# A change to a kernel

A Trainium2 kernel in raw Bass. Each change is traced through the code before it is run; then its result is given, and at the end why.

## The inputs

From the reference program:

~~~python
D_MODEL = 1024
BATCH = 1
SEQ = 256
DEPTH = 2
DEC_BATCH = 8
DEC_SEQ = 4
PAST_LEN = 1024
PAGE_SIZE = 128
N_EVEN = (DEPTH + 1) // 2
N_ODD = DEPTH // 2
H_A = 8
D_A = 64
Q_BLOCK = 128
MIX_A = H_A * D_A
H_B = 4
DK_B = 128
DV_B = 128
CONV_W = 4
DELTA_CHUNK = 64
CONV_DIM = H_B * (2 * DK_B + DV_B)
MIX_B = H_B * DV_B
MIX_EVEN = MIX_A + MIX_B
EVEN_WIDTHS = (MIX_A, MIX_A, MIX_A, H_A, CONV_DIM, H_B, H_B, MIX_B)
EVEN_PROJ = MIX_A * 3 + H_A + CONV_DIM + 2 * H_B + MIX_B
D_C = 2 * D_MODEL
H_C = 8
GD_C = D_C // H_C
CHUNK_C = 128
N_GROUPS = 4
EXPERTS_PER_GROUP = 8
N_EXPERTS = N_GROUPS * EXPERTS_PER_GROUP
TOP_K_INNER = 2
D_EXPERT = 256
EPS = 1e-6
kernel_name = 'fox_deltanet_gmlp_hmoe_step'
~~~

The reference program's inputs, by name, type and shape:

~~~text
x_prompt: float32 [1, 256, 1024]
x_sample: float32 [8, 4, 1024]
cache_k: float32 [1, 80, 128, 8, 64]
cache_v: float32 [1, 80, 128, 8, 64]
cache_logf: float32 [1, 80, 128, 8]
state_delta: float32 [1, 8, 4, 128, 128]
state_conv: float32 [1, 8, 3, 1536]
page_table: int32 [8, 8]
norm_mix: float32 [2, 1024]
norm_ffn: float32 [2, 1024]
norm_final: float32 [1024]
w_in_even: float32 [1, 1024, 3600]
w_out_even: float32 [1, 1024, 1024]
fox_forget_bias: float32 [1, 8]
dn_conv_w: float32 [1, 4, 1536]
dn_a_log: float32 [1, 4]
dn_dt_bias: float32 [1, 4]
dn_norm_w: float32 [1, 128]
w_in_odd: float32 [1, 1024, 4096]
gm_ln_w: float32 [1, 2048]
gm_ln_b: float32 [1, 2048]
gm_spatial_w: float32 [1, 8, 128, 128]
gm_spatial_b: float32 [1, 8, 128]
w_out_odd: float32 [1, 2048, 1024]
moe_router_group: float32 [2, 1024, 4]
moe_router_expert: float32 [2, 1024, 32]
moe_w_gate: float32 [2, 32, 1024, 256]
moe_w_up: float32 [2, 32, 1024, 256]
moe_w_down: float32 [2, 32, 256, 1024]
~~~

## The kernel

This version passes the check below. Parts that the changes do not touch are left out, as marked.

~~~python
from contextlib import ExitStack
import concourse.bass as bass
from concourse import mybir
F32 = mybir.dt.float32
I32 = mybir.dt.int32
ALU = mybir.AluOpType
ACT = mybir.ActivationFunctionType
AX = mybir.AxisListType
P = 128
D = 1024
KD = D // P
TP, NB, QS = 256, 8, 4
TS = NB * QS
# ... lines 14 to 17 left out
NPAIR = HA // 2
# ... lines 19 to 21 left out
NCT = 12
# ... lines 23 to 27 left out
DE = 256
FT = DE // P
EC = 32
CS = 2 * EC
QE = P // EC
ECODE = 512
NOWHERE = 1.0e6
QC = D // 4
ROUNDS = (TP + TS) // EC
NQ = NE // QE
# ... lines 38 to 44 stand in the diff
X_EXPERT = QE * X_TURN + QE - 1
SWAPPABLE = QE * X_TURN
# ... lines 47 to 58 stand in the diff
  x_new ws_loaded ws_ps ws_done   gm_v_ps gm_v gm_u_ps gm_u gm_sum gm_sq
 gm_m_ps gm_m gm_t_ps gm_t gm_o_ps rl_ps rl_sb rt_e4x rt_exp2 rt_oh rank_ps flag_ready meta_rdy
 p_rdy p_chain pw_rdy spb_ps spb_act spb_dve g_ps xgd xga gu_ps silu act t_ps at_ev dn_ps y_ev o_ps xadd
# ... lines 62 to 65 left out
def build(nc, t):
    ctx = ExitStack()
    with ctx:
        def sb(name, shape, dt=F32):
            return ctx.enter_context(nc.sbuf_tensor(name, shape, dt))
        s = Named({n: ctx.enter_context(nc.semaphore(n)) for n in SEMS})
        s_w = [ctx.enter_context(nc.semaphore(f"w_slot{i}")) for i in range(RSLOTS)]
        s_k = [ctx.enter_context(nc.semaphore(f"k_slot{i}")) for i in range(4)]
        s_v = [ctx.enter_context(nc.semaphore(f"v_quad{i}")) for i in range(2)]
        ps = ctx.enter_context(nc.psum_tensor("ps", [P, 8, 512], F32))
        x = sb("x", [P, 3, D])
        htok = sb("htok", [P, 3, D])
        hT = sb("hT", [P, KD, T])
        arena = sb("arena", [P, RSLOTS * UNIT + 5240])
        ring = arena[:, 0:RSLOTS * UNIT].rearrange("p (s n) -> p s n", s=RSLOTS)
        work = arena[:, SLOTS * UNIT:]
# ... lines 82 to 88 stand in the diff
        bsel = sb("bsel", [P, NB])
        code = sb("code", [P, QE * EC])
        pcode = sb("pcode", [P, NQ])
        turn_of = sb("turn_of", [P, NQ])
        esr = sb("esr", [P, NE])
        osel = sb("osel", [P, EC + 1])
        fold = sb("fold", [P, 16])
# ... lines 96 to 110 stand in the diff
            return sm[:, i:i + n]
        ss, rms, rr, epsb = col(0, 15), col(15, 15), col(30, 15), col(45)
        biasrow, alog, expa, fz = col(46, 16), col(62, 4), col(66, 4), col(70, 48)
# ... lines 114 to 132 left out
        def wk(off, *dims):
# ... lines 134 to 136 left out
            a = work[:, off:off + n]
# ... lines 138 to 206 left out
        M = (RSLOTS - SLOTS) * UNIT
# ... lines 208 to 211 left out
        av = wk(M + 3072, 2, DE)
# ... lines 213 to 218 left out
        xgT = [xgf[:, 0:KD * (P + EC)].rearrange("p (k c) -> p k c", k=KD),
               xgf[:, KD * (P + EC):].rearrange("p (k c) -> p k c", k=KD)]
        nfw = ring[:, 12, 0:D]
        lvf = lvl[:, :, :].rearrange("p a b -> p (a b)")
        pl = lvf[:, 0:3 * (P + EC)].rearrange("p (t c) -> p t c", t=3)
        hot_code, hot_x = lvf[:, 480:512], lvf[:, 512:608].rearrange("p (t c) -> p t c", t=3)
# ... lines 225 to 232 stand in the diff
        fl = cnt[:, 36:37]
        hx = cnt[:, 37:38]
# ... lines 235 to 258 left out
        def kview(u):
            return ring[:, u % SLOTS, :].rearrange("p (k c) -> p k c", k=KD)
# ... lines 261 to 267 left out
        SEQ = [("unit", u) for u in range(MOE_UNITS)]
        in_slot = [[w for p, w in enumerate(SEQ) if p % RSLOTS == sl] for sl in range(RSLOTS)]
        def place(what):
            sl = SEQ.index(what) % RSLOTS
            return sl, in_slot[sl].index(what)
        def moe_slot(r, u):
            return place(("unit", u))[0] if isinstance(r, int) else u % MSLOTS
# ... lines 275 to 283 left out
        def wait_first(eng, layer, what):
            sl, i = place(what)
            eng.wait_ge(s_w[sl], 16 * (slot_loads(sl, layer) + i + 1))
        def wait_moe(eng, layer, r, u):
            if isinstance(r, int):
                wait_first(eng, layer, ("unit", u))
            else:
                sl = u % MSLOTS
                eng.wait_ge(s_w[sl], 16 * (slot_loads(sl, layer) + len(in_slot[sl]) - RL + u // MSLOTS + 1) + r * (16 * RL))
# ... lines 293 to 310 left out
        def x_bank(k):
            return (5, 6, 7, 0)[k % 4]
        def rms_no(n):
            return (0, 3, 4, 5, 6)[n]
        def rows_no(n):
            return (0, 3, None, 6, 9)[n]
        V_ORDER = [(0, 0), (0, 1), (1, 0), (1, 1), "s0", (2, 0), (2, 1), (3, 0), (3, 1), "s1"]
        U_ORDER = [(0, 0), (0, 1), (1, 0), (1, 1), "s0", (2, 0), (2, 1), "s1", (3, 0), (3, 1)]
        NPROJ = len(V_ORDER)
        def v_no(ev):
            return V_ORDER.index(ev) + 1
        def u_no(ev):
            return U_ORDER.index(ev) + 1
# ... lines 324 to 354 left out
        def _(sp):
            for i, (r0, n) in enumerate(TOK):
                src = t["x_prompt"][0, r0:r0 + n, :] if i < 2 else t["x_sample"].rearrange("b q d -> (b q) d")
                sp.dma_start(x[0:n, i, :], src).then_inc(s.x_loaded, 16)
# ... lines 359 to 367 left out
            for dst, src in small:
                sp.dma_start(dst, src).then_inc(s.small_loaded, 16)
            def load(sl, src):
                sp.dma_start(ring[:, sl, :].rearrange("p (a b) -> p a b", a=src.shape[1]) if len(src.shape) == 3
                             else ring[:, sl, :], src).then_inc(s_w[sl], 16)
# ... lines 373 to 379 left out
            def odd_used(j):
                if j < 8:
                    sp.wait_ge(s.gm_v_ps, v_no("s0" if j < 4 else "s1"))
                elif j < 16:
                    sp.wait_ge(s.gm_u_ps, u_no("s0" if j < 12 else "s1" if j < 14 else (3, 1)))
# ... lines 385 to 397 left out
            def down_half(layer, u, which, hf):
                sl, cs = moe_slot(0, u), slice(512 * hf, 512 * (hf + 1))
                sp.dma_start(ring[:, sl, :].rearrange("p (c d) -> p c d", c=FT)[:, :, cs],
                             WD[layer, bass.ds(which, 1)].rearrange("e (p c) d -> p (e c) d", p=P)[:, :, cs])\
                    .then_inc(s.wd_half if hf else s_w[sl], 16)
# ... lines 403 to 411 left out
            def round_free(layer, r, u):
                q, j = u // MSLOTS, u % MSLOTS
# ... lines 414 to 417 left out
            def first_loads(layer):
                for u in range(RSLOTS, MOE_UNITS):
                    if u == MSLOTS * X_TURN:
                        sp.wait_ge(s.flag_ready, layer + 1)
                    which = None
                    if u >= MSLOTS * X_TURN:
# ... lines 424 to 429 left out
                for u in range(MOE_UNITS - QE, MOE_UNITS):
                    down_half(layer, u, sp.value_load(perm[0:1, place_of(u):place_of(u) + 1], min_val=0, max_val=NE - 1), 1)
            def odd_load(j):
                load(oslot(j), odd_src[j])
            def odd_first(r):
                sp.wait_ge(s.gu_ps, past(0, r, NQ, NQ))
                for j in (0, 1, 6, 7):
                    odd_load(j)
                sp.wait_ge(s.dn_ps, past(0, r, NQ, NQ))
                for j in range(2, 6):
                    odd_load(j)
            def final_weights(r):
                sp.wait_ge(s.gu_ps, past(1, r, NQ, NQ))
                sp.dma_start(nfw, t["norm_final"].rearrange("(o d) -> o d", o=1).partition_broadcast(P))\
                    .then_inc(s.ws_loaded, 16)
            for u in range(SLOTS):
# ... lines 446 to 452 left out
            assert len(rest) == REST
            for dst, src in rest:
                sp.dma_start(dst, src).then_inc(s.rest_loaded, 16)
# ... lines 456 to 462 stand in the diff
                n = (4 * (t // NPAGE) + bl) * NPAGE + t % NPAGE
                return sp.value_load(ptab[0:1, n:n + 1], min_val=0, max_val=ck.shape[0] - 1)
            def k_batch(t):
                if t == 2:
                    sp.wait_ge(s.conv_raw, NCT)
# ... lines 468 to 470 left out
                elif t > 3:
                    sp.wait_ge(s.kt_ps, 4 * (t - 4) + 4)
                for bl in range(4):
                    page = pages[t, bl] if (t, bl) in pages else page_no(t, bl)
                    sp.dma_start(kbuf[t % 4][bl:P:4].rearrange("p j c -> p (j c)"), ck[bass.ds(page, 1)]
# ... lines 476 to 482 left out
            sp.wait_ge(s.vpage_free, 64)
            for u in range(14, EVEN_UNITS):
                load(u % SLOTS, even_src[u])
            sp.wait_ge(s.sa_o, 6)
            sp.wait_ge(s.pa_o, HA)
            sp.dma_start(S0[:, :, :], t["state_delta"][0].rearrange("b h k v -> k (b h) v")).then_inc(s.s0_loaded, 16)
            for layer in range(2):
# ... lines 490 to 511 left out
                with sp.Else():
                    for sl in range(MSLOTS):
                        wait_first(sp, layer, in_slot[sl][-1])
                        sp.sem_inc(s_w[sl], 16 * (ROUNDS - 1) * RL)
# ... lines 516 to 524 left out
            for j, i in enumerate(ROWS_FIRST):
                r0, m = TOK[i]
                sp.wait_ge(s.h_ready, rows_no(4) + j + 1)
                dst = t["y_prompt"][0, r0:r0 + m, :] if i < 2 else t["y_sample"].rearrange("b q d -> (b q) d")
                sp.dma_start(dst, htok[0:m, i, :]).then_inc(s.out_misc, 16)
# ... lines 530 to 532 left out
        def _(pool):
# ... lines 534 to 536 left out
                n[0] += 1
                ins.then_inc(s.pool_chain, 1)
                pool.wait_ge(s.pool_chain, n[0])
# ... lines 540 to 546 stand in the diff
            ch(nc.gpsimd.memset(cum[:, :], 1.0))
            sel(ut, [[1, P]], 0, -1)
            ch(nc.gpsimd.memset(osel[:, :], 0.0))
# ... lines 550 to 574 left out
            ch(nc.gpsimd.iota(code[:, :].rearrange("p (e c) -> p e c", e=QE), pattern=[[ECODE, QE], [1, EC]], base=0,
                              channel_multiplier=0, allow_small_or_imprecise_dtypes=True))
            for j in range(QE):
                ch(nc.gpsimd.iota(pcode[EC * j:EC * (j + 1), :], pattern=[[QE * ECODE, NQ]], base=ECODE * j,
# ... lines 579 to 581 left out
            ch(nc.gpsimd.iota(esr[:, :], pattern=[[ECODE, NE]], base=-1, channel_multiplier=0,
                              allow_small_or_imprecise_dtypes=True))
            nc.gpsimd.iota(rev[:, :], pattern=[[-1, NE]], base=NE, channel_multiplier=0,
# ... lines 585 to 591 stand in the diff
                    for pg in range(NPAGE):
# ... lines 593 to 599 stand in the diff
                                        bc(nw[:, 2 * l + 1, :].rearrange("p (k o) -> p k o", o=1), [P, KD, NG + NE]),
                                        ALU.mult).then_inc(s.pool_chain, 1)
            cvp = t["cache_v"][0]
            pool.wait_ge(s.proj_ps, 28)
            pages = {}
            def page_no(grp, qd, bl, gi):
                n = (4 * grp + bl) * NPAGE + 4 * qd + gi
                return pool.value_load(ptab[0:1, n:n + 1], min_val=0, max_val=cvp.shape[0] - 1)
            def v_load(grp, qd):
                for bl in range(4):
                    for gi in range(4):
                        page = pages[qd, bl, gi] if grp else page_no(grp, qd, bl, gi)
                        pool.dma_start(vquad[gi:P:4, qd, bl].rearrange("p j c -> p (j c)"),
                                       cvp[bass.ds(page, 1)].rearrange("a (p j) h d -> (a p) (j h d)", j=4))\
# ... lines 614 to 620 left out
            pool.wait_ge(s.vpage_free, 16)
            v_load(1, 0)
            pool.wait_ge(s.vpage_free, 32)
# ... lines 624 to 628 left out
        def _(pe):
            mm = nc.tensor.matmul
            tr = nc.tensor.transpose
            def hT_copied(n, k):
                pe.wait_ge((s.hT_dve, s.hT_act)[k % 2], 4 * n + k // 2 + 1)
            def transpose_k(n, k, tiles=ROWS_FIRST):
# ... lines 635 to 638 left out
                if 1 in tiles:
                    last.then_inc(s.hT_ps, 1)
            def transpose_tile(src, j, late=()):
                for k in range(KD):
# ... lines 643 to 647 left out
                    if j == 2:
                        last.then_inc(s.hT_ps, 1)
# ... lines 650 to 682 left out
            for j in range(3):
                pe.wait_ge(s.h_ready, j + 1)
                transpose_tile(htok, j)
            def small():
                pe.wait_ge(s.pool_chain, consts_made)
                pe.wait_ge(s.small_loaded, 16 * SMALL)
# ... lines 689 to 757 left out
            def past_sums(grp):
                if grp == 0:
                    pe.wait_ge(s.ks_done, 1)
# ... lines 761 to 772 left out
            def pa_scores(h):
# ... lines 774 to 779 left out
                mm(b[:, P:P + TP], bc(nlf[:, 0, h:h + 1], [P, P]), cum[:, 0:TP], start=False, stop=False,
                   skip_group_check=True)
# ... lines 782 to 793 left out
            def pa_out(h):
# ... lines 795 to 801 left out
                mm(b[:, 0:TP], vtok[:, 0, P * pr:P * (pr + 1)], pPT[:, h % 2, 0:TP], start=True, stop=False,
                   skip_group_check=True)
                mm(b[:, P:TP], vtok[:, 1, P * pr:P * (pr + 1)], pPT[:, h % 2, TP:384], start=False, stop=True,
                   skip_group_check=True).then_inc(s.pa_o_ps, 1)
# ... lines 806 to 820 left out
            def k_transpose(n):
# ... lines 822 to 824 left out
                if kt_before(n) >= 0:
                    pe.wait_ge(s.kt_act if kt_by_act(kt_before(n)) else s.kt_dve, kt_count(kt_before(n)))
                for c in range(NPAIR):
                    last = tr(ps[:, kt_bank(n), P * c:P * (c + 1)], kbuf[t % 4][:, n % 4, P * c:P * (c + 1)], ident[:, :])
                last.then_inc(s.kt_ps, 1)
            def page_cols(pg):
                return ps[:, pg // 4, :].rearrange("p (j g a) -> p g j a", g=4, j=4)[:, pg % 4]
            def k_scores(t, done=None):
                grp, pg = t // NPAGE, t % NPAGE
                pe.wait_ge(s.kt_act, kt_count(4 * t + 2 if t != 8 else 30))
                pe.wait_ge(s.kt_dve, kt_count(4 * t + 3))
# ... lines 836 to 840 left out
                last.then_inc(s.kpage_free if done is None else done, 1)
            def past_bias(grp):
                pe.wait_ge(s.ks_done, grp + 2)
                if grp:
                    pe.wait_ge(s.sa_exp, 3)
                for w in range(2):
                    mm(ps[:, w, :], rep_q[0:TS, :], cbias[0:TS, grp, 512 * w:512 * (w + 1)], start=True, stop=False,
                       skip_group_check=True)
                o = ps[:, 2, 0:TS]
                mm(o, rep_q[0:TS, :], bc(cbias[0:TS, grp, 1023:1024], [TS, TS]), start=True, stop=False,
                   skip_group_check=True)
# ... lines 852 to 883 left out
            def k_scores_own(grp):
# ... lines 885 to 888 left out
                last.then_inc(s.kpage_free, 1)
            def weights_turned(grp, js):
                for j in js:
                    if j % 4 == 0:
                        pe.wait_ge(s.sa_exp, 3 * grp + j // 4 + 1)
# ... lines 894 to 897 left out
                if 8 in js:
                    last.then_inc(s.sa_pt_ps, 1)
            def values(grp):
                for qd in range(2):
                    pe.wait_ge(s_v[qd], 256 * (grp + 1))
                    for j in range(4):
                        for bl in range(4):
                            mm(ps[32 * bl:32 * bl + 32, 7, :], sPT[:, 4 * qd + j, 32 * bl:32 * bl + 32],
                               vquad[:, qd, bl, j], start=qd == 0 and j == 0, stop=False, skip_group_check=True)\
                                .then_inc(s.vpage_free, 1)
# ... lines 908 to 910 left out
                last.then_inc(s.sa_o_ps, 1)
            def outputs_turned(grp):
                pe.wait_ge(s.sa_o, 3 * grp + 1)
                for c in range(NPAIR):
                    last = tr(ps[:, 5, P * c:P * (c + 1)], sO[:, P * c:P * (c + 1)], ident[:, :])
                last.then_inc(s.sa_o_ps, 1)
            pe.wait_ge(s.dl_qk, 8)
            for grp in range(2):
                for n in range(36 * grp, 32 * grp + 32):
                    if n == 4:
                        past_bias(0)
                        pe.wait_ge(s.ks_done, 3)
                    if n == 38:
                        pe.wait_ge(s.sa_o, 3)
# ... lines 925 to 929 left out
                if grp == 0:
# ... lines 931 to 934 left out
                    pe.wait_ge(s.kt_dve, kt_count(34))
                    weights_turned(0, (8,))
                    pe.wait_ge(s.sa_pt, 1)
# ... lines 938 to 940 left out
                else:
# ... lines 942 to 951 left out
                    pe.wait_ge(s.sa_pt, 2)
# ... lines 953 to 962 left out
            for l in range(7):
# ... lines 964 to 975 left out
                if l == 0:
                    pe.wait_ge(s.sa_o, 6)
# ... lines 978 to 1018 left out
            def o_prompt(h):
# ... lines 1020 to 1022 left out
                for i in range(2):
                    mm(b[:, P * i:P * (i + 1)], wv[:, i, h, :], dQK[:, i, h, :], start=(i == 0), stop=False,
                       skip_group_check=True)
                mm(b[:, P:TP], Sp[:, 0, h, :], cv[:, h, P:TP], start=False, stop=False, skip_group_check=True)
            def o_sample(h):
                o, hs = ps[:, 6 + h % 2, TP:T], slice(TS * h, TS * (h + 1))
                mm(o, q4[hs, :], ident[hs, hs], start=False, stop=False, skip_group_check=True)
                mm(o, v4[hs, :], dq4[hs, :], start=False, stop=True, skip_group_check=True).then_inc(s.dl_o_ps, 1)
# ... lines 1031 to 1072 left out
            def moe(layer, n):
# ... lines 1074 to 1090 left out
                mm(rk, one[0:1, :], bc(esr[0:1, :].rearrange("p (o e) -> p o e", o=1), [1, 3, NE]), start=True, stop=False,
                   skip_group_check=True)
# ... lines 1093 to 1097 left out
                mm(rk[:, 2, :], one, ohs[:, 1, :], start=False, stop=True, skip_group_check=True).then_inc(s.rank_ps, 1)
# ... lines 1099 to 1103 left out
                def round_(r, part, ask=None):
# ... lines 1105 to 1107 left out
                    def gather(q, ks):
                        for k in ks:
                            if k == 0:
# ... lines 1111 to 1113 left out
                                if first and q == 0:
                                    pe.wait_ge(s.h_ready, rows_no(n) + 3)
                            if k >= 3:
                                W((s.xgd, s.xga)[(k - 3) % 2], 4 * NQ, 4 * q + (k - 3) // 2 + 1)
                            w = P + EC if first and q == X_TURN else P
# ... lines 1119 to 1122 left out
                    def gate_up(q, ks):
                        if 0 in ks:
                            for j in range(2 * QE):
                                wait_moe(pe, layer, r, MSLOTS * q + j)
                            if q >= 2:
                                W(s.act, NQ, q - 1)
                        for k in ks:
# ... lines 1130 to 1135 stand in the diff
                        if KD - 1 in ks:
                            last.then_inc(s.gu_ps, 1)
                    def spread():
# ... lines 1139 to 1151 left out
                    def down(q):
                        for j in range(QE):
                            wait_moe(pe, layer, r, MSLOTS * q + 2 * QE + j)
# ... lines 1155 to 1157 left out
                        for f in range(FT):
                            for hf in range(2):
                                for j in range(QE):
                                    w = ring[:, moe_slot(r, MSLOTS * q + 2 * QE + j), :].rearrange("p (c d) -> p c d", c=2)
                                    last = mm(ps[EC * j:EC * (j + 1), 3 + hf, :], avT[:, q % 2, f, EC * j:EC * (j + 1)],
                                              w[:, f, 512 * hf:512 * (hf + 1)], start=f == 0, stop=f == FT - 1)
                        last.then_inc(s.dn_ps, 1)
                    def down_half(hf):
# ... lines 1166 to 1168 left out
                        else:
                            for j in range(QE):
                                wait_moe(pe, layer, r, MSLOTS * q + 2 * QE + j)
# ... lines 1172 to 1221 left out
                    def hot_gate_up():
                        sl, n_ = place(("unit", MSLOTS * X_TURN + 2 * (X_EXPERT % QE)))[0], DE // QE
# ... lines 1224 to 1321 left out
            def project(base, ev, bank):
                if ev in ("s0", "s1"):
                    a = 4 * (ev == "s1")
# ... lines 1325 to 1327 left out
                    for k in range(KD):
                        for qr in range(4):
                            last = mm(ps[TS * qr:TS * (qr + 1), 4, 0:QC], hT[:, k, TP:T],
                                      ring[:, oslot(a + qr), QC * k:QC * (k + 1)], start=k == 0, stop=k == KD - 1)
                else:
                    n, i = ev
                    for k in range(KD):
                        if base == 0 and ev == V_ORDER[0]:
                            hT_copied(2, k)
                        last = mm(ps[:, bank, :], hT[:, k, P * i:P * (i + 1)],
                                  ring[:, oslot(2 * n):oslot(2 * n) + 2, QC * k:QC * (k + 1)], start=k == 0, stop=k == KD - 1)
                return last
            for ev in V_ORDER:
                bank = None
                if ev == "s1":
                    pe.wait_ge(s.gm_v, v_no("s0"))
                elif ev != "s0":
                    n, i = ev
                    bank = (2 * n + i) % 4
                    if i == 0:
                        wait_odd(pe, 2 * n)
                        wait_odd(pe, 2 * n + 1)
                    if n >= 2:
                        pe.wait_ge(s.gm_v, v_no((n - 2, i)))
                project(0, ev, bank).then_inc(s.gm_v_ps, 1)
# ... lines 1353 to 1363 left out
            def mix(h):
                if h >= 2:
                    pe.wait_ge(s.gm_t, 2 * h - 2)
                for i in range(2):
                    last = mm(ps[:, 5 + h % 2, QC * i:QC * (i + 1)], wmT[:, h, :], vrow[:, i, QC * h:QC * (h + 1)],
                              start=True, stop=True)
                last.then_inc(s.gm_m_ps, 1)
            def mix_samples():
                for a in range(2):
                    for qr in range(4):
                        h = 4 * a + qr
                        last = mm(ps[TS * qr:TS * (qr + 1), 7, QC * a:QC * (a + 1)], wS[0:TS, h, :],
                                  vrow[0:TS, 2, QC * h:QC * (h + 1)], start=True, stop=True)
                last.then_inc(s.gm_m_ps, 1)
            for ev in U_ORDER:
                bank = None
                if ev == "s0":
                    pe.wait_ge(s.gm_v, v_no("s1"))
                elif ev == "s1":
                    pe.wait_ge(s.gm_u, u_no("s0"))
                else:
                    n, i = ev
                    bank = (2 * n + i) % 4
                    if ev == (3, 0):
                        pe.wait_ge(s.gm_sum, 6)
                        pe.wait_ge(s.ws_done, 2 * HC + 2)
                        mix(0)
                        mix_samples()
                        mix(1)
# ... lines 1393 to 1399 left out
                project(8, ev, bank).then_inc(s.gm_u_ps, 1)
            def product_rows(h):
                pe.wait_ge(s.gm_m, h + 1)
                for e in range(2):
# ... lines 1404 to 1406 left out
                    bank = 7 if e == 0 else 5 + h % 2
                    for i in range(3):
                        last = tr(ps[:, bank, P * i:P * (i + 1)], urow[:, i, P * c:P * (c + 1)], ident[:, :])
# ... lines 1410 to 1437 left out
        def _(act):
# ... lines 1439 to 1444 left out
            act.dma_start(nw[:, 0, :], t["norm_mix"][0].rearrange("(p k) -> p k", k=KD)).then_inc(s.x_loaded, 16)
            act.dma_start(wsm[:, :, 0:8], w_in[:, :, 1536:1544]).then_inc(s.small_loaded, 16)
            act.dma_start(wsm[:, :, 8:16], w_in[:, :, 3080:3088]).then_inc(s.small_loaded, 16)
            def hT_odd(n_, k):
                act.wait_ge(s.hT_ps, KD * n_ + k + 1)
                if n_ % 2:
                    A_(hT[:, k, :], ps[:, x_bank(k), 0:T], ACT.Copy).then_inc(s.hT_act, 1)
                else:
                    A_(hT[:, k, :], ps[:, k, 0:T], ACT.Copy, scale=nw[:, n_, k:k + 1]).then_inc(s.hT_act, 1)
            def scale_rows(n_, i):
                m = TOK[i][1]
                act.wait_ge(s.rr_done, rms_no(n_) + 1)
                A_(htok[0:m, i, :].rearrange("t (k p) -> t p k", k=KD), x[0:m, i, :].rearrange("t (p k) -> t p k", k=KD),
                   ACT.Copy, scale=rr[0:m, 3 * n_ + i:3 * n_ + i + 1]).then_inc(s.h_ready, 1)
            def square(n_, i):
                m = TOK[i][1]
                A_(htok[0:m, i, :], x[0:m, i, :], ACT.Square,
                   accum_out=ss[0:m, 3 * n_ + i:3 * n_ + i + 1]).then_inc(s.ss_done, 1)
            def root(n_, j, i0, i1):
                act.wait_ge(s.ss_done, 3 * n_ + j)
                A_(rms[:, 3 * n_ + i0:3 * n_ + i1], ss[:, 3 * n_ + i0:3 * n_ + i1], ACT.Sqrt, scale=1.0 / D,
                   bias=epsb).then_inc(s.rms_done, 1)
# ... lines 1467 to 1478 left out
            act.wait_ge(s.x_loaded, 64)
# ... lines 1480 to 1496 left out
            for c in range(28):
# ... lines 1498 to 1516 left out
                if c == 14:
                    act.wait_ge(s.proj_done, NCT)
# ... lines 1519 to 1522 left out
                if c == 16:
                    act.wait_ge(s.conv_done, NCT)
# ... lines 1525 to 1528 left out
            def store_rows(i):
                r0, m = TOK[i]
                for nm, src in (("k", ktok), ("v", vtok)):
                    if i < 2:
                        dst = t[nm + "_prompt"][0, 0, r0:r0 + m].rearrange("l h d -> l (h d)")
                    else:
                        dst = t[nm + "_sample"][0].rearrange("b l h d -> (b l) (h d)")
                    act.dma_start(dst, src[0:m, i, :]).then_inc(s.out_misc, 16)
                dst = t["logf_prompt"][0, 0, r0:r0 + m] if i < 2 else t["logf_sample"][0].rearrange("b l h -> (b l) h")
                act.dma_start(dst, lf[0:m, i, :]).then_inc(s.out_misc, 16)
# ... lines 1539 to 1541 left out
            for h in range(HA):
# ... lines 1543 to 1555 left out
                if h in (5, HA - 1):
# ... lines 1557 to 1562 left out
                    last.then_inc(s.ks_done, 1)
            act.wait_ge(s.cst_done, 1)
            act.dma_start(t["conv_sample"][0].rearrange("b w c -> (b w) c"), cst[0:24, :]).then_inc(s.out_misc, 16)
            act.dma_start(t["conv_prompt"][0, 0], cst[24:27, :]).then_inc(s.out_misc, 16)
            def k_tile(m):
                act.wait_ge(s.kt_ps, m + 1)
                if m == 4:
                    act.wait_ge(s.out_misc, 16 * 11)
                if m >= 8 and m % 4 == 0:
                    act.wait_ge(s.kpage_free, m // 4 - 1)
                A_(kpT[m // 4 % 2][:, m % 4].rearrange("p c (b a) -> p c a b", b=4),
                   ps[:, kt_bank(m), :].rearrange("p (c a b) -> p c a b", c=NPAIR, b=4), ACT.Copy).then_inc(s.kt_act, 1)
            for grp in range(2):
                for m in range(36 * grp, 32 * grp + 32, 2):
                    k_tile(m)
                act.wait_ge(s.sa_max, grp + 1)
                for q in range(2):
                    A_(sS[:, 512 * q:512 * (q + 1)].rearrange("p (j a g) -> p j g a", j=4, g=4),
                       ps[:, q, :].rearrange("p (j g a) -> p j g a", j=4, g=4), ACT.Exp, bias=pmax[:, 16 + grp:17 + grp],
                       accum_out=psx[:, 3 * grp + q:3 * grp + q + 1]).then_inc(s.sa_exp, 1)
                A_(sS[:, 1024:1056], ps[:, 2, 0:TS], ACT.Exp, bias=pmax[:, 16 + grp:17 + grp],
                   accum_out=psx[:, 3 * grp + 2:3 * grp + 3]).then_inc(s.sa_exp, 1)
                act.wait_ge(s.sa_pt_ps, grp + 1)
                ch(A_(sPT[:, 0:8, :], ps[:, 5:7, :].rearrange("p a (b c) -> p (a b) c", c=P), ACT.Copy))
                A_(sPT[0:TS, 8, :], ps[0:TS, 7, 0:P], ACT.Copy).then_inc(s.sa_pt, 1)
# ... lines 1588 to 1604 left out
            act.wait_ge(s.sa_o_ps, 4)
            for e in range(2):
                dst = mixT[64 * e:64 * e + 64, 0:NPAIR, TP + 16:TP + 32].rearrange("p c (b q) -> p c b q", b=4)
# ... lines 1608 to 1610 left out
                last.then_inc(s.sa_o, 1)
# ... lines 1612 to 1648 left out
            def moe(layer, n_):
# ... lines 1650 to 1659 left out
                def round_(r, part, ask=None):
# ... lines 1661 to 1669 left out
                    def turn(q):
# ... lines 1671 to 1673 left out
                        A_(sg[:, q % 2], ps[:, q % 2, 0:DE], ACT.Silu).then_inc(s.silu, 1)
                        if first and q == X_TURN:
                            act.wait_ge(s.hot_ps, 4 * layer + 2)
                            A_(hot_sg, ps[:, (X_TURN + 1) % 2, 0:DE // QE], ACT.Silu).then_inc(s.hot_act, 1)
# ... lines 1678 to 1694 left out
                        if first and q == X_TURN:
                            act.wait_ge(s.hot_ps, 4 * layer + 3)
                            A_(hot_y, ps[:, 7, 0:QC], ACT.Copy).then_inc(s.hot_act, 1)
# ... lines 1698 to 1735 left out
            def gelu(ev, dst, sums):
                if ev in ("s0", "s1"):
                    for qr in range(4):
                        un = 4 * (ev == "s1") + qr
                        acc_ = {"accum_out": lsum[0:TS, 16 + un:17 + un]} if sums else {}
                        last = A_(dst[0:TS, 2, QC * un:QC * (un + 1)], ps[TS * qr:TS * (qr + 1), 4, 0:QC], ACT.Gelu,
                                  scale=rr[0:TS, 8:9], **acc_)
                else:
                    n, i = ev
                    acc_ = {"accum_out": lsum[:, 8 * i + n:8 * i + n + 1]} if sums else {}
                    last = A_(dst[:, i, 512 * n:512 * (n + 1)], ps[:, (2 * n + i) % 4, :], ACT.Gelu,
                              scale=rr[:, 6 + i:7 + i], **acc_)
                return last
            for ev in V_ORDER:
                act.wait_ge(s.gm_v_ps, v_no(ev))
                gelu(ev, vrow, True).then_inc(s.gm_v, 1)
            for ev in U_ORDER:
# ... lines 1753 to 1773 left out
        def _(dve):
# ... lines 1775 to 1780 left out
            def inverse(n_, j, i0, i1):
                dve.wait_ge(s.rms_done, rms_no(n_) + j)
                V.reciprocal(rr[:, 3 * n_ + i0:3 * n_ + i1], rms[:, 3 * n_ + i0:3 * n_ + i1]).then_inc(s.rr_done, 1)
            def hT_even(n_):
                for k in range(0, KD, 2):
                    dve.wait_ge(s.hT_ps, KD * n_ + k + 1)
                    if n_ % 2:
                        V.tensor_copy(hT[:, k, :], ps[:, x_bank(k), 0:T]).then_inc(s.hT_dve, 1)
                    else:
                        V.tensor_scalar(hT[:, k, :], ps[:, k, 0:T], nw[:, n_, k:k + 1], None,
                                        ALU.mult).then_inc(s.hT_dve, 1)
# ... lines 1792 to 1802 left out
            V.memset(wsm[:, :, 16:EC], 0.0).then_inc(s.fz_copied, 1)
            for j, i in enumerate(ROWS_FIRST):
# ... lines 1805 to 1807 left out
                V.tensor_scalar(htok[0:m, i, :], x[0:m, i, :], rr[0:m, i:i + 1], None, ALU.mult).then_inc(s.h_ready, 1)
# ... lines 1809 to 1849 left out
            for c in range(NCT):
# ... lines 1851 to 1853 left out
                for w in range(CW):
                    sc = cwc[:, w * NCT + c:w * NCT + c + 1]
# ... lines 1856 to 1873 left out
                for i in range(2):
                    last = V.tensor_scalar(maskA[:, h, P * i:P * (i + 1)], negS, nlf[:, i, h:h + 1], None, ALU.add)
            last.then_inc(s.cw_done, 1)
# ... lines 1877 to 1883 stand in the diff
                if pg == 0:
                    last = V.tensor_copy(dst, src)
                else:
                    last = V.tensor_tensor(dst, src, acc[:, :, 32 * pg - 32:32 * pg], ALU.add)
                ch(last)
            V.tensor_copy(rep_q[0:TS, :].rearrange("p (b q) -> p b q", q=QS),
                          bc(ident[0:TS, 0:TS].rearrange("p (b q) -> p b q", q=1), [TS, TS, QS])).then_inc(s.ks_done, 1)
            def rows_copied(n, dst, i, bank):
                m = TOK[i][1]
                dve.wait_ge(s.kv_ps, n)
                V.tensor_copy(dst[0:m, i, :], ps[0:m, bank, :]).then_inc(s.kv_copied, 1)
# ... lines 1895 to 1903 left out
            for h in range(HA + 2):
# ... lines 1905 to 1916 left out
                if h == 1:
                    dve.wait_ge(s.first_ps, 5)
                    V.tensor_copy(cst[0:27, :], ps[0:27, 5:8, :].rearrange("p a b -> p (a b)")).then_inc(s.cst_done, 1)
# ... lines 1920 to 1928 left out
            def k_tile(m):
                dve.wait_ge(s.kt_ps, m + 1)
                if m == 5:
                    dve.wait_ge(s.out_misc, 16 * 11)
                if m >= 8 and m % 4 == 1:
                    dve.wait_ge(s.kpage_free, m // 4 - 1)
                V.tensor_copy(kpT[m // 4 % 2][:, m % 4].rearrange("p c (b a) -> p c a b", b=4),
                              ps[:, kt_bank(m), :].rearrange("p (c a b) -> p c a b", c=NPAIR, b=4)).then_inc(s.kt_dve, 1)
# ... lines 1937 to 1954 left out
            def key_products(i):
# ... lines 1956 to 1958 left out
                for w, dst in ((0, dLT), (1, dQK)):
# ... lines 1960 to 1964 left out
                    else:
                        V.tensor_tensor(dst[0:m, i, :, 0:m], src, dDT[0:m, i, :, 0:m], ALU.mult).then_inc(s.dl_kk, 1)
            for grp in range(2):
                for m in range(36 * grp + 1, 32 * grp + 32, 2):
                    k_tile(m)
                dve.wait_ge(s.sa_s_ps, grp + 1)
                V.tensor_reduce(pmax[:, 16 + grp:17 + grp], ps[:, 0:3, :].rearrange("p a b -> p (a b)")[:, 0:1056],
                                AX.X, ALU.max, negate=True).then_inc(s.sa_max, 1)
# ... lines 1973 to 1977 left out
                dve.wait_ge(s.sa_exp, 3 * grp + 3)
# ... lines 1979 to 1984 left out
                dve.wait_ge(s.sa_o_ps, 2 * grp + 1)
                V.tensor_scalar(sO, ps[:, 7, :], pinv[:, 16 + grp:17 + grp], None, ALU.mult).then_inc(s.sa_o, 1)
                if grp:
                    continue
                dve.wait_ge(s.sa_o_ps, 2)
                for e in range(2):
                    dst = mixT[64 * e:64 * e + 64, 0:NPAIR, TP:TP + 16].rearrange("p c (b q) -> p c b q", b=4)
# ... lines 1992 to 1994 left out
                    last.then_inc(s.sa_o, 1)
# ... lines 1996 to 2096 left out
            def moe(layer, n_):
# ... lines 2098 to 2321 left out
                def opening():
# ... lines 2323 to 2325 left out
                    else:
                        dve.wait_ge(s.ws_loaded, 80)
                        for j, i in enumerate(ROWS_FIRST):
# ... lines 2329 to 2331 left out
                            V.scalar_tensor_tensor(htok[0:m, i, :], x[0:m, i, :], rr[0:m, 12 + i:13 + i], nfw[0:m, :],
                                                   ALU.mult, ALU.mult).then_inc(s.h_ready, 1)
# ... lines 2334 to 2348 left out
            dve.wait_ge(s.rest_loaded, 16 * REST)
# ... lines 2350 to 2380 left out
            for h in range(HC):
                if h == 0:
                    dve.wait_ge(s.gm_m_ps, 2)
                    dve.wait_ge(s.gm_u, u_no("s1"))
# ... lines 2385 to 2417 left out
~~~

## The check

Each version is built for the chip and then run in the instruction-level simulator with its race detector on. The run must end, and the outputs must be finite and agree with the reference within bounds. A version can fail by a data race, a semaphore race, a deadlock, NaN or inf, wrong values, a read of memory that it has not written, or a refusal by the build. The simulator fills memory that was never written with NaN and refuses most reads of bytes that still belong to an earlier tile. The race detector takes semaphore waits and drains, with what follows from them, as order. Queue order serves between TensorE's matmuls and transposes, except in the row-tile case below; on another engine it does not order a compute instruction's write after an earlier compute instruction's read, whatever the distance. It also counts as data races, when nothing orders them, two engines on one PSUM bank and 32-partition quadrant, reads included; two matmuls from different row tiles of one tiling mode into one bank and quadrant; and two Pool instructions in which different Q7 cores both read or both write the same 16 partitions, the cores being counted from each operand's start partition. A wait on an engine's compute instruction covers its earlier compute instructions. Most reads of SBUF or PSUM bytes last written under another tensor's name are refused, padding included.

## Change 1, to the kernel above

~~~diff
--- before.py
+++ after.py
@@ -38,7 +38,7 @@
 PC = 2 * NQ + 1
 SMALL, REST = 8, 7
 SLOTS = 8
-MSLOTS, RSLOTS = 3 * QE, 18
+MSLOTS, RSLOTS = 3 * QE, 19
 UNIT = 2048
 EVEN_UNITS, ODD_UNITS, MOE_UNITS = 18, 24, MSLOTS * NQ
 X_TURN = 2
@@ -47,12 +47,12 @@
 DC = 2048
 NU = DC // P
 HC = 8
-SEMS = """x_loaded small_loaded rest_loaded pagetab_loaded ss_done rms_done h_ready hT_ps hT_dve hT_act
+SEMS = """x_loaded small_loaded rest_loaded ss_done rms_done h_ready hT_ps hT_dve hT_act
  first_ps fz_copied   fz_ln
  proj_ps proj_done w_used kv_ps kv_copied    cs27 cst_done cw_done
   conv_raw conv_done
  pa_s_ps pa_max pa_exp pa_p pa_pt_ps pa_pt pa_o_ps pa_o
- kpage_free vpage_free kt_ps kt_act kt_dve ks_done bias_pages sa_s_ps sa_max sa_exp sa_pt_ps sa_pt sa_o_ps sa_o
+ kpage_free vpage_free kt_ps kt_act kt_dve ks_done pages_in sa_s_ps sa_max sa_exp sa_pt_ps sa_pt sa_o_ps sa_o
  s0_loaded dl_sq dl_ss_ps dl_rms dl_qk dl_tok_ps dl_tok dl_R_ps dl_eR dl_cols_ps dl_cols dl_dt dl_dtx dl_kk_ps dl_kk
  dl_mt dl_u_ps dl_u dl_t_ps dl_t dl_scaled dl_w_ps dl_w dl_qdec   dl_s_ps dl_s
  dl_o_ps dl_o dl_osq dl_oss_ps dl_orms dl_mixed dl_vexp dl_su_ps dl_su dl_st_out
@@ -82,7 +82,7 @@
         vquad = ring[:, 0:SLOTS, :].rearrange("p (q b) (j c) -> p q b j c", b=4, j=4)
         cum = sb("cum", [P, 2 * P])
         ident = sb("ident", [P, P])
-        neg2 = sb("neg2", [P, 2 * P])
+        neg2 = work[:, 25720 + NCT * P:25720 + (NCT + 2) * P]
         negS, negT = neg2[:, 0:P], neg2[:, P:2 * P]
         lvl = sb("lvl", [P, 7, P])
         msk = sb("msk", [TS, 4, TS])
@@ -96,15 +96,16 @@
         rev = sb("rev", [P, NE])
         nw = sb("nw", [P, 5, KD])
         sm = sb("sm", [P, 520])
-        wsm = sb("wsm", [P, KD, EC])
+        wsm = work[:, 25720 + (NCT + 2) * P:25720 + (NCT + 4) * P].rearrange("p (k c) -> p k c", k=KD)
         wr = sb("wr", [P, 2, KD, NG + NE])
         ptab = sb("ptab", [1, NB * NPAGE], I32)
         flag = sb("flag", [1, 2], I32)
         perm = sb("perm", [1, NE], I32)
         lfp = sb("lfp", [P, 2, NPAGE, 32])
         cs27 = sb("cs27", [P, NCT, 27])
-        cst = sb("cst", [P, NCT * P])
-        lfn = sb("lfn", [TS, P])
+        cst = work[:, 25720:25720 + NCT * P]
+        hot = sb("hot", [P, 416])
+        lfn = hot[0:TS, 0:P]
         ut, one = cum[:, 0:P], cum[:, P:2 * P]
         same, utS, negTS, negQS = (msk[:, i, :] for i in range(4))
         def col(i, n=1):
@@ -225,8 +226,8 @@
         hot_avT, hot_av = (lvf[:, o:o + FT * EC].rearrange("p (f c) -> p f c", f=FT) for o in (480, 544))
         hot_pT = lvf[:, 608:608 + T]
         hot_pw = wk(M + 960, 3, QE * EC)
-        hot_y, hot_sg = cst[:, 0:QC], cst[:, QC:QC + DE // QE]
-        hot_w = cst[:, 512:608].rearrange("p (t c) -> p t c", t=3)
+        hot_y, hot_sg = hot[:, 0:QC], hot[:, QC:QC + DE // QE]
+        hot_w = hot[:, 320:416].rearrange("p (t c) -> p t c", t=3)
         over, shift = cnt[:, 40:72], cnt[:, 72:104]
         nov, hrev, hcd, ok = (cnt[:, 104 + i:105 + i] for i in range(4))
         swap_x = cnt[:, 0:32]
@@ -456,7 +457,7 @@
             for u in range(SLOTS, 14):
                 even_used(u - SLOTS)
                 load(u % SLOTS, even_src[u])
-            sp.wait_ge(s.pagetab_loaded, 16)
+            sp.wait_ge(s.pages_in, 16)
             ck = t["cache_k"][0]
             pages = {}
             def page_no(t, bl):
@@ -540,7 +541,7 @@
             def sel(ap, pattern, base, cm, fill=0.0, op=ALU.is_ge):
                 ch(nc.gpsimd.affine_select(out=ap, in_=ap, compare_op=op, fill=fill, base=base,
                                            pattern=pattern, channel_multiplier=cm))
-            pool.dma_start(ptab[:, :], t["page_table"].rearrange("(o b) n -> o (b n)", o=1)).then_inc(s.pagetab_loaded, 16)
+            pool.dma_start(ptab[:, :], t["page_table"].rearrange("(o b) n -> o (b n)", o=1)).then_inc(s.pages_in, 16)
             ch(nc.gpsimd.memset(ident[:, :], 0.0))
             sel(ident[:, :], [[-1, P]], 0, 1, 1.0, ALU.not_equal)
             ident_made = n[0]
@@ -585,7 +586,7 @@
                            allow_small_or_imprecise_dtypes=True).then_inc(s.pool_chain, 1)
             n[0] += 1
             consts_made = n[0]
-            pool.wait_ge(s.pagetab_loaded, 16)
+            pool.wait_ge(s.pages_in, 16)
             cl = t["cache_logf"][0]
             for grp in range(2):
                 with pool.Fori(0, 4) as bl:
@@ -593,7 +594,7 @@
                         page = pool.value_load(ptab[0:1, bass.ds(bl * NPAGE + (grp * 32 + pg), 1)], min_val=0,
                                                max_val=cl.shape[0] - 1)
                         pool.dma_start(lfp[:, grp, pg, bass.ds(bl * 8, 8)],
-                                       cl[bass.ds(page, 1)].rearrange("a r h -> r (a h)")).then_inc(s.bias_pages, 16)
+                                       cl[bass.ds(page, 1)].rearrange("a r h -> r (a h)")).then_inc(s.pages_in, 16)
             pool.wait_ge(s.rest_loaded, 16 * REST)
             for l in range(2):
                 nc.gpsimd.tensor_tensor(wr[:, l], wr[:, l],
@@ -1130,6 +1131,13 @@
                             W((s.xgd, s.xga)[k % 2], 4 * NQ, 4 * q + k // 2 + 1)
                             for j in range(QE):
                                 sl = moe_slot(r, MSLOTS * q + 2 * j)
+                                if sl == RSLOTS - 1:
+                                    for up in range(2):
+                                        last = mm(ps[EC * j:EC * (j + 1), q % 2, DE * up:DE * (up + 1)],
+                                                  xgT[q % 2][:, k, EC * j:EC * (j + 1)],
+                                                  ring[:, moe_slot(r, MSLOTS * q + 2 * j + up), DE * k:DE * (k + 1)],
+                                                  start=k == 0 and not up, stop=k == KD - 1 and bool(up), skip_group_check=True)
+                                    continue
                                 last = mm(ps[EC * j:EC * (j + 1), q % 2, :], xgT[q % 2][:, k, EC * j:EC * (j + 1)],
                                           ring[:, sl:sl + 2, DE * k:DE * (k + 1)],
                                           start=k == 0, stop=k == KD - 1)
@@ -1877,7 +1885,7 @@
             dve.wait_ge(s.dl_rms, 1)
             V.reciprocal(rec[:, :], rec[:, :]).then_inc(s.dl_rms, 1)
             dve.wait_ge(s.cs27, 2)
-            dve.wait_ge(s.bias_pages, 16 * 64)
+            dve.wait_ge(s.pages_in, 16 * 65)
             ch(V.tensor_scalar(lfp[:, :, :, :], lfp[:, :, :, :], -1.0, None, ALU.mult))
             for pg in range(NPAGE):
                 dst, src = acc[:, :, 32 * pg:32 * pg + 32], lfp[:, :, pg, :]
~~~

### Trace

1. Hunks, in order.
- RSLOTS goes 18 to 19. This touches the arena, ring, `s_w`, M, SEQ placement and every ring slot of the first MoE round.
- SEMS drops `pagetab_loaded` and `bias_pages` and adds `pages_in`.
- `neg2`, `wsm` and `cst` become views of `work` from 25720. `hot` [P, 416] is new, and `lfn` is a view of it.
- `hot_y`, `hot_sg` and `hot_w` move from `cst` to `hot`.
- The sp wait, the ptab DMA, the pool wait, the 64 logf DMAs and the dve wait move to `pages_in`.
- `gate_up` gains a split form for `sl == RSLOTS - 1`, writing bank q%2, quadrant j.

2. Sizes. The arena is 19*2048+5240 = 44152 floats, and `work` starts at 8*2048 = 16384, so it holds 27768. `cst` takes 25720 to 27256, `neg2` takes 27256 to 27512, and `wsm` takes 27512 to 27768. The last view ends exactly at the end. Growth is 2048+416 added, less 256+256+1536+128 = 2176 removed, so 288 floats or 1152 bytes per partition. The full total cannot be formed from the printed lines.

3. Do the new views collide with live data? Before the change `work` had 26*2048... corrected: it had 18*2048+5240-16384 = 25720 floats. The views therefore sit beyond every offset that the even layer could have used. M is now 22528, so the MoE scratch at `wk(M + 3072, 2, DE)` covers 25600 to 26112 and meets `cst`. `cst` leaves by two act DMAs on `out_misc`. With nine store DMAs these make 11, and act and dve wait `16 * 11` inside the past-key loop, well before the MoE. For `cst` the question closes there. The last readers of `neg2` and `wsm` are partly left out. Their visible roles (masks, small projection weights) belong to the even layer.

4. `hot`: `hot_y` is 0:256, `hot_sg` 256:320 and `hot_w` 320:416, all disjoint and inside 416. `lfn` is hot[0:32, 0:128], under the tensor name `hot`. It used to be separate from `hot_y`. Its users are left out, but its name ties it to the even layer's log-forget values, which end before `hot_y` is written at turn 2 of the MoE.

5. `pages_in`. ptab adds 16. Pool waits for 16 before issuing any logf DMA, so only ptab's DMA can bring the value to 16, and sp's wait for 16 therefore proves that ptab landed. The logf DMAs number 2*4*8 = 64, giving 16*65 in total, which is what dve waits for. That is the complete count, so no partial completion can satisfy it. The semaphore count is unchanged: one name fewer in SEMS, one more in `s_w`.

6. `gate_up`. The first slot of a pair is (12q + 2j) % 19. For q=0 the slots are 0, 2, 4, 6. For q=1, j=3 the unit is 18, slot 18, and its up half is unit 19 in slot 0. The old slice sl:sl+2 would leave the ring there, and the split handles it. At k=0, up=0 has `start=True`, which clears the bits of the bank's quadrant j and writes columns 0:256. up=1 has start False, finds clear bits in columns 256:512 and overwrites. From k=1 both halves accumulate. The Trainium skill's PSUM page describes this as the legal form for two groups in one bank and quadrant with disjoint columns. The other j values use other quadrants. `last` is the final matmul at k=7. For odd slots such as 24%19 = 5 the pair 5, 6 is contiguous. The hot expert's unit 24+6 = 30 lies in slot 11 and its partner in 12, also contiguous. This hunk closes.

7. `nfw` is ring slot 12. In the first round slot 12 holds units 12, 31, 50, 69 and 88. Unit 88 is turn 7, offset 4, a gate weight read by `gate_up(7)`. `final_weights` waits for all NQ of `gu_ps` first. This closes.

8. `odd_first` also reuses ring slots, under this pair of waits:
`sp.wait_ge(s.gu_ps, past(0, r, NQ, NQ))`, then `for j in (0, 1, 6, 7): odd_load(j)`, and only after `dn_ps` are j = 2..5 loaded.
What do slots 0 to 7 hold at the end of the first round? With 18 slots, turn 7 is units 84 to 95. Gate/up units 84..91 sit in slots 12..17, 0, 1, and down units 92..95 sit in 2..5. Slots 6 and 7 hold units 78 and 79, gate/up of turn 6. The printed split matches this exactly: 0, 1, 6, 7 are free after the last gate/up, while 2..5 must wait for down.

9. The same sum with 19 slots: 84..91 are in slots 8..15, 92 in 16, 93 in 17, 94 in 18, and 95 in slot 95 - 5*19 = 0. Units 77..83 occupy slots 1..7, and 80..83 are turn 6's down weights. Slot 0 now holds turn 7's last down unit, read in PE's `down_half` with j=3 through `moe_slot(r, MSLOTS * q + 2 * QE + j)`. `odd_load` into slot 0 waits only for the eighth `gu_ps`.

10. Does anything else order it? `gate_up(7)` waits for units 84 to 91 (`for j in range(2 * QE)`), so its increment says nothing about unit 95's DMA or its readers. PE's `down_half(1)` comes later and signals `dn_ps`, which sp awaits only after the four loads. The odd DMA into slot 0 is thus unordered with PE's read of unit 95, and with the DMA writes of unit 95's second half (`wd_half`); the skill's DMA page gives no order between two DMAs on one queue.

11. Could `oslot` avoid slot 0? Its definition is left out. Eight loads are live together for `V_ORDER`, and slots from 8 up are `work` memory. `project` takes adjacent pairs `oslot(2 * n):oslot(2 * n) + 2`. For the 18-slot version to be ordered in round 0, the early group has to cover 0, 1, 6, 7, which includes slot 0. Could `odd_first` serve only the later rounds? There the slots are u % 12, with gate/up in 0..7, and holding back 2..5 would serve no purpose. The split exists for the first-round layout. The call itself is left out, but the `sp.Else()` arm after one round points to round 0 as a live path.

12. Slot 18 itself covers work 20480..22528, which is even-layer space until freed. The first loads into slots 8 and up and their waits are left out, so nothing is concluded there.

13. Weighing. The views, the merged semaphore and the split matmul all hold. The unchanged `odd_first` still encodes 18 slots: its early load into slot 0 meets unit 95, whose second-half DMA and down matmuls nothing orders against it. Wrong weights could follow. The forecast is a data race on ring slot 0 at the end of layer 0's MoE, with the hidden `oslot` and call site as the remaining doubt.

Verdict before the run: it fails with a data race (chance of passing: 17 in 100).

### Result

The version failed with a data race.

~~~text
RaceCondition: Single-core race (core 0)
WRITE(arena) without proper synchronization with prior op WRITE(arena) that updates wd_half to 64, but this WRITE only waited on wd_half >= 0. Both are SDMA packets (numbered per (queue, engine) ring, over the whole run, in the order their producers registered them): prior is packets on HWDGE queue of SP (qSPDynamicHW) engines 0,1,2,3,4,5,6,7,8,9,10,11,12,13,14,15 (#197 on engine 0); current is packets on HWDGE queue of SP (qSPDynamicHW) engines 0,1,2,3,4,5,6,7,8,9,10,11,12,13,14,15 (#198 on engine 0): same ring (engine 0), but no packet from #197 up to (not including) #198 carries DMB or WB,  [cut]
Prior Instruction I-2194 :  SP DMACopy out=[dt.float32@arena_set+512:[[44152, 128], [1024, 2], [1, 512]], R64[SP_bcreg0_lo:SP_bcreg0_hi]] in=[dt.float32@in_moe_w_down_set:R[SP_tmp_2192][[1024, 256], [1, 1], [1, 512]], R64[SP_bcreg0_lo:SP_bcreg0_hi]] queue=qSPDynamicHW mode=Copy oob_is_err=True cce_op=AluOpType.bypass single_packet=False ant_dge_precooked=False  update:S[wd_half]+=16
Current Instruction I-2379 :  SP DMACopy wait:S[gu_ps]>=8 out=[dt.float32@arena_set:[[44152, 128], [256, 8], [1, 256]]] in=[dt.float32@in_w_in_odd_set+2048:[[4096, 1024], [1, 1], [1, 256]]] queue=qSPDynamicHW mode=Copy oob_is_err=True cce_op=AluOpType.bypass single_packet=False ant_dge_precooked=False  update:S[w_slot0]+=16
~~~

## Trying a fix

Steps 8 to 11 found it: I-2194 is unit 95's second half, which raises `wd_half` to 64; I-2379 is the slot 0 load behind only `gu_ps` 8. By step 9's layout, slots 1 to 3 may go early; 0 needs `dn_ps`, and 4 to 7 are held back with it.

~~~diff
--- before.py
+++ after.py
@@ -435,8 +435,8 @@
             def odd_first(r):
                 sp.wait_ge(s.gu_ps, past(0, r, NQ, NQ))
-                for j in (0, 1, 6, 7):
+                for j in (1, 2, 3):
                     odd_load(j)
                 sp.wait_ge(s.dn_ps, past(0, r, NQ, NQ))
-                for j in range(2, 6):
+                for j in (0, 4, 5, 6, 7):
                     odd_load(j)
             def final_weights(r):
~~~

The `dn_ps` wait already covered all four last down units, both halves, in the 18-slot layout, so it should now cover unit 95 and turn 6's down slots. Slots 1 to 3 hold gate and up units 77 to 79. Counts and space stay unchanged, and each slot still gets one load. The remaining risk is a second fault in left-out code, likely slot 18's first load in either layer or `round_free`. Chance of passing: 68 in 100.

The patched version passed the check.

The run confirms the patch, though the patched version was not run on a chip. It cures the fault and keeps all of change 1. It gives up the early start of odd loads 0, 6 and 7, and starts 2 and 3 early instead. That 0 needs `dn_ps` is shown. Whether 4 to 7 need it rests on left-out lines: `oslot`, and the order of `down(6)` and `gate_up(7)`.

## Why change 1 failed

A load into a ring slot must be ordered after the slot's previous load and after that load's last reader. The Trainium skill's DMA page gives the first half: a shared ring does not order two DMAs' writes. Before the change the early slots held only gate/up units, which the awaited count covered. A chip would be harmed too: new weights may land before the down matmuls read the slot, or be overwritten by the late load (not run).

The trace in hindsight. Steps 8 to 10 decided it; step 10 named the DMA-against-DMA pair that the message reports. Step 11 inferred a hidden `oslot` and call site; the message settles the slot and the wait of the first early load. Step 9 noted down units 80 to 83 but did not ask whether odd loads 6 and 7 overtake `down(6)`; that order is left out, and the patched version defers both loads. Steps 3, 4 and 12 leaned on left-out lines; the patched version keeps those views and slot 18, and passed.

To carry over. When a ring's slot count changes, recompute which unit each slot holds last, and check every hard-coded list of slots reloaded behind a wait: the wait must cover both the load and the last reader of that unit.
